# A change to a kernel

A Trainium2 kernel in raw Bass. Each change is traced through the code before it is run; then its result is given, and at the end why.

## The inputs

From the reference program:

~~~python
D_MODEL = 1024
BATCH = 1
SEQ = 512
DEPTH = 2
N_A = DEPTH // 2
N_B = DEPTH - N_A
H_A = 4
DK_A = D_MODEL // H_A
DV_A = 2 * DK_A
WIDTH_A = H_A * DV_A
CHUNK = 128
ROPE_BASE_A = 10000.0
H_B = 16
QK_NOPE = 128
QK_ROPE = 64
V_HEAD = 128
Q_LORA = 768
KV_LORA = 512
WIDTH_B = H_B * V_HEAD
Q_BLOCK = 128
ROPE_BASE_B = 10000.0
IN_A = H_A * DK_A * 2 + WIDTH_A + WIDTH_A
IN_B = Q_LORA + WIDTH_B
DEEPNORM_ALPHA = (2.0 * DEPTH) ** 0.25
DEEPNORM_BETA = (8.0 * DEPTH) ** -0.25
DEPTH_2 = 1
MIX_WIDTH = D_MODEL
POOL_WIDTH = MIX_WIDTH // 2
POOL_WINDOWS = (2, 4, 8, 16)
N_POOL_GROUPS = len(POOL_WINDOWS)
POOL_GROUP = POOL_WIDTH // N_POOL_GROUPS
NA_WIDTH = MIX_WIDTH - POOL_WIDTH
NA_HEAD_DIM = 64
NA_HEADS = NA_WIDTH // NA_HEAD_DIM
GRID_W = 64
WIN_ROWS = 8
WIN_COLS = 16
COL_BLOCK = 16
COL_BAND = 2 * WIN_COLS
N_COL_BLOCKS = GRID_W // COL_BLOCK
D_FF = 4 * D_MODEL
IN_WIDTH = POOL_WIDTH + 3 * NA_WIDTH
EPS = 1e-6
_drawn_inputs = setup_inputs
def setup_inputs(seed=0):
    out = dict(first_inputs(seed))
    for name, value in second_inputs(seed + 1).items():
        if name != "x":
            out[name + "_2"] = value
    return out
def setup_inputs(seed=0):
    import zlib
    import numpy as np
    out = dict(_drawn_inputs(seed))
    spreads = {}
    factors = {'b_q_norm': 8.0,
     'kv_norm': 8.0,
     'norm_mix_g_2': 4.723,
     'norm_mlp_g_2': 3.364,
     'final_g_2': 2.868}
    for name, (base, spread) in spreads.items():
        noise = np.random.default_rng([zlib.crc32(name.encode()), seed]).standard_normal(out[name].shape)
        drawn = base * np.exp(spread * noise) if base else spread * noise
        out[name] = __import__('jax').numpy.asarray(drawn.astype(out[name].dtype))
    for name, factor in factors.items():
        out[name] = (out[name] * factor).astype(out[name].dtype)
    return out
~~~

## The kernel

This version passes the check below. Parts that the changes do not touch are left out, as marked.

~~~python
from collections import namedtuple
from contextlib import ExitStack
import numpy as np
import concourse.bass as bass
from concourse import mybir
F32 = mybir.dt.float32
F32R = mybir.dt.float32r
BF16 = mybir.dt.bfloat16
ALU = mybir.AluOpType
ACT = mybir.ActivationFunctionType
AX = mybir.AxisListType.X
P = 128
SEQ = 512
# ... lines 14 to 20 left out
HA, DKA, DVA = 4, 256, 512
# ... lines 22 to 59 left out
PK = 4
# ... lines 61 to 70 left out
HALF = SEQ // 2
COL_CG, COL_QG, COL_PS = 0, KC, KC + KQ
COLS = COL_PS + 4
KT_AT = [0, 512, 896, 1152]
Q_ORDER = (3, 0, 2, 1)
TURNS = [(0, 3), (0, 0), (0, 2), (0, 1), (1, 3), (1, 2), (1, 1), (2, 3), (2, 2), (3, 3)]
TRI = 1280
LAST = ((0, 0), (1, 0), (0, 1), (2, 0), (2, 1), (3, 0), (3, 1))
SPLITS = 9
AQ, A_B11, AK, A_B21, A_B22, A_T1, A_T2, A_T3, A_T4 = range(9)
A_B12 = 9
A_PANEL = {AQ: 0, AK: 1, A_B11: 2, A_B21: 3, A_B12: 4, A_B22: 5}
BY_POOL = {AQ: 0, A_B11: 1, AK: 2, A_B21: 3, A_B22: 4}
BY_DVE = {A_T1: 0, A_T2: 1, A_T3: 2, A_T4: 3}
S_ORDER = (3, 2, 1, 0)
SUMS_AT = {(1, A_B11): (0,), (1, A_B22): (1, 2, 3), (2, A_B11): (4,), (2, A_B22): (5, 6), (3, A_B11): (7,)}
# ... lines 87 to 95 left out
        self.eng, self.sem, self.n, self.i, self.per = eng, sem, 0, 0, 0
# ... lines 97 to 106 left out
def program(nc, t, out):
    with ExitStack() as ctx:
# ... lines 109 to 113 left out
        def sem(name):
            return ctx.enter_context(nc.semaphore(name))
# ... lines 116 to 139 left out
        with ExitStack() as h:
            vs_b = sb("vs_b", [P, 2, 2, PK, HALF], F32R, h)
# ... lines 142 to 151 left out
        with ExitStack() as h:
# ... lines 153 to 159 left out
            gate = sb("gate", [P, TT, DVA], F32, h)
            s_hi = sb("s_hi", [P, TRI], F32R, h)
            s_lo = sb("s_lo", [P, TRI], F32R, h)
            decay = sb("decay", [P, SEQ], F32, h)
            rope_a = sb("rope_a", [P, 2, SEQ], F32, h)
            work = sb("work", [P, 4, SEQ], F32, h)
# ... lines 166 to 298 left out
        a_shi = sem("a_shi")
        a_slo = sem("a_slo")
# ... lines 301 to 306 left out
        a_m = sem("a_m")
# ... lines 308 to 313 left out
        b_cms = sem("b_cms")
        b_csd = sem("b_csd")
        b_crs = sem("b_crs")
        b_ctok = sem("b_ctok")
        b_ct = sem("b_ct")
        b_chi = sem("b_chi")
        b_clo = sem("b_clo")
        b_ql = sem("b_ql")
        b_qss = sem("b_qss")
        b_qms = sem("b_qms")
        b_qsd = sem("b_qsd")
        b_qrs = sem("b_qrs")
        b_qtok = sem("b_qtok")
        b_qtl = sem("b_qtl")
        b_qt = sem("b_qt")
        b_qhi = sem("b_qhi")
        b_qlo = sem("b_qlo")
        b_ktok = sem("b_ktok")
        b_kr = sem("b_kr")
        b_kr32 = sem("b_kr32")
        b_krhi = sem("b_krhi")
        b_krlo = sem("b_krlo")
        a_ld = (*landed, aux["ropeb"], aux["kr"])
# ... lines 337 to 342 stand in the diff
        m_qlo = sem("m_qlo")
        m_kv = sem("m_kv")
        m_kvhi = sem("m_kvhi")
        m_kvlo = sem("m_kvlo")
        m_s = sem("m_s")
        m_nb = sem("m_nb")
        m_exp = sem("m_exp")
        m_p = sem("m_p")
        m_t = sem("m_t")
        m_pthi = sem("m_pthi")
        m_ptlo = sem("m_ptlo")
        m_g = sem("m_g")
        m_th = sem("m_th")
        m_gt = sem("m_gt")
        m_o = sem("m_o")
        m_og = sem("m_og")
        l_mk = sem("l_mk")
        l_dup = sem("l_dup")
        l_w = sem("l_w")
        l_wl = sem("l_wl")
        l_v = sem("l_v")
        l_vt = sem("l_vt")
        l_u = sem("l_u")
# ... lines 366 to 477 left out
        ADD, SUB = ALU.add, ALU.subtract
# ... lines 479 to 486 left out
        A_STAGE = {AQ: 0, A_B22: 0, AK: 1, A_B12: 1, A_T3: 1, A_B11: 2, A_T1: 2, A_T2: 2, A_T4: 2, A_B21: 3}
        kept1 = grow[:, :].rearrange("p (a n) -> p a n", a=2)
        xt_k = xres[:, :, :].rearrange("p t (a n) -> p (t a) n", a=2)
        def a_staged(h, j):
            if j == A_B21:
                return (oT[:, 8:12, :] if h == 0 else gate[:, :, :]).rearrange("p a n -> p (a n)")
# ... lines 493 to 496 left out
        def a_operand(j):
            h, t = slice(0, HALF), slice(HALF, SEQ)
            return {A_B11: (xhi[:, 0:4, h], xlo[:, 0:4, h]), A_T1: (vs_a[:, 0, 0], vs_a[:, 0, 1]),
                    A_T2: (vs_a[:, 1, 0], vs_a[:, 1, 1]), A_T3: (vs_b[:, 0, 0], vs_b[:, 0, 1]),
                    A_B22: (vs_b[:, 1, 0], vs_b[:, 1, 1]), A_B21: (xhi[:, 4:8, h], xlo[:, 4:8, h]),
# ... lines 502 to 508 left out
        def _(sp):
# ... lines 510 to 516 left out
            for c, r in enumerate(FIRST_W):
# ... lines 518 to 523 left out
            for h in range(HA):
                if h == 0:
                    head_load(h, A_B11)
# ... lines 527 to 529 left out
                    head_load(h, AK)
                    head_load(h, A_B21)
                else:
                    sp.wait_ge(g_plo, 10 * h)
                    sp.wait_ge(g_sum, 3 + 4 * h - 1)
                    head_load(h, AQ)
                    sp.wait_ge(g_dlo, 8 * h - 2)
                    head_load(h, AK)
                    sp.wait_ge(g_dlo, 8 * h)
                    head_load(h, A_B11)
                sp.wait_ge(g_plo, 10 * h + 2)
                head_load(h, A_B22)
                if h:
                    sp.wait_ge(a_on, 4 * h)
                    head_load(h, A_B21)
# ... lines 545 to 554 left out
            sp.wait_ge(g_sum, 3 + 4 * HA - 1)
# ... lines 556 to 558 left out
            sp.wait_ge(a_m, 7 * HA)
# ... lines 560 to 620 left out
            def up_load(n):
# ... lines 622 to 629 left out
                to = up_set(n)[0]
                c, c2 = slice(512 * (i % 4), 512 * (i % 4) + 512), slice(1024 * (i % 2), 1024 * (i % 2) + 1024)
                if n % 2 == 0:
                    sp.dma_start(to[:, 0:512], t["usum"][0, i // 4, :, c]).then_inc(d_ld[(UA + n) % 3], 16)
                    sp.dma_start(to[:, 512:1536], t["w"][UP + 8 + i // 2, :, c2]).then_inc(d_ld[(UA + n) % 3], 16)
                else:
                    sp.dma_start(to[:, 0:512], t["w"][UP + 4 + i // 4, :, c]).then_inc(d_ld[(UA + n) % 3], 16)
                    sp.dma_start(to[:, 512:1024], t["usum"][1, i // 4, :, c]).then_inc(d_ld[(UA + n) % 3], 16)
# ... lines 638 to 650 left out
        def _(pool):
            def split_lo(p, width=PAN, n=0):
                for s in range(2):
# ... lines 654 to 656 left out
                    pool.tensor_tensor(lo[:, r], stage[p % 2][:, r], hi[:, r].bitcast(F32), ALU.subtract
                                       ).then_inc(w_lo, 1)
            def add_to_sum(st, i, g, src, copies, sums):
# ... lines 660 to 662 left out
                pool.dma_start(sum_panel(st, i, g), src, accum_op=ALU.add, max_dma_last_dim=8192).then_inc(t_sum, 16)
# ... lines 664 to 673 left out
            def up_sum(k, g):
                pool.wait_ge(t_copy, 16 * ((12, 20)[k] + 1))
                pool.dma_start(t["usum"][k, g, :, :], t["w"][UP + g, :, 0:PAN], accum_op=ALU.add, max_dma_last_dim=8192
                               ).then_inc(t_sum, 16)
            def weights_lo(st, d):
                hi, lo = seven_parts(st, d)
                for b in range(2):
                    r = slice(b * PAN // 2, (b + 1) * PAN // 2)
                    pool.wait_ge(d_thi, 2 * (st.at + d) + b + 1)
                    pool.tensor_tensor(lo[:, r], seven_stage(st, d)[:, r], hi[:, r].bitcast(F32), ALU.subtract
                                       ).then_inc(d_tlo, 1)
            def operand_lo(st, d):
                hi, lo = operand_parts(st, d)
                pool.wait_ge(d_shi, st.op + d + 1)
                pool.tensor_tensor(lo, operand(st, d), hi.bitcast(F32), ALU.subtract).then_inc(d_slo, 1)
            def head_lo(h, j):
                hi, lo = a_parts(h, j)
                for b in range(2):
                    r = slice(b * PAN // 2, (b + 1) * PAN // 2)
                    pool.wait_ge(g_hi, 2 * (SPLITS * h + j) + b + 1)
                    pool.tensor_tensor(lo[:, r], a_staged(h, j)[:, r], hi[:, r].bitcast(F32), ALU.subtract
                                       ).then_inc(g_plo, 1)
            for c, r in enumerate(FIRST_W):
# ... lines 697 to 705 stand in the diff
                            if i < 4:
                                sum_step(AO, i, (4, 8), 0)
                            else:
                                add_to_sum(AO, 1 if i < 6 else 3, i % 2, sum_panel(AO, 0 if i < 6 else 1, i % 2), 8,
                                           4 if i < 6 else 6)
            pool.wait_ge(g_plo, 10 * HA)
            pool.sem_inc(w_lo, 2 * B0 - 10 * HA)
            weights_lo(AO, 0)
            weights_lo(AO, 1)
            pool.wait_ge(t_sum, 16 * 8)
            pool.wait_ge(w_lo, 2 * (B0 + 1))
            for p in range(B0 + 1, M0 - 1):
                split_lo(p)
                up_sum(0, p - B0 - 1)
            split_lo(M0 - 1, PAN_R)
            up_sum(0, 3)
            for m in range(3 * PAIRS):
                split_lo(M0 + m, PANEL if m % 3 == 0 else PAN)
                if m < 3:
                    up_sum(1, m)
                elif m == 3:
                    up_sum(1, 3)
                if 3 <= m < 11:
# ... lines 729 to 736 left out
            def quarter(p, s):
                (hi, lo), r = parts(p), slice(s * PAN // 4, (s + 1) * PAN // 4)
                pool.wait_ge(w_hi, MORE + 2 * p + s // 2 + 1)
                last = pool.tensor_tensor(lo[:, r], stage[p % 2][:, r], hi[:, r].bitcast(F32), ALU.subtract)
                if s % 2:
                    last.then_inc(w_lo, 1)
            def band_lo(hp):
# ... lines 744 to 747 left out
                pool.tensor_tensor(nv_lo[:, b, :, :], nv[:, b, :, :], nv_hi[:, b, :, :].bitcast(F32), ALU.subtract
# ... lines 749 to 765 left out
            def up_lo(n, halves=(0, 1)):
                for b in halves:
# ... lines 768 to 770 left out
                    pool.tensor_tensor(lo[:, r], x[:, r], hi[:, r].bitcast(F32), ALU.subtract).then_inc(d_tlo, 1)
# ... lines 772 to 775 left out
            pool.tensor_tensor(up_s4, up_s2, up_x[:, 4:8, :], ALU.subtract).then_inc(d_sum, 2)
# ... lines 777 to 781 left out
        def _(pe):
# ... lines 783 to 860 left out
            def seven(st, d, blocks, dst=None, c0=0, c1=512, start=False):
                s_hi, s_lo = operand_parts(st, d)
# ... lines 863 to 865 left out
                for kk in range(PK):
                    if kk % 2 == 0:
                        pe.wait_ge(d_tlo, 2 * (st.at + d) + kk // 2 + 1)
                    for a in blocks:
                        r = slice(a * P, (a + 1) * P)
                        to = bank[st.banks[f][a]][:, c0:c1] if dst is None else dst
                        last = split_dots(pe, to, s_hi[:, kk, r], s_lo[:, kk, r], wh[:, kk, c0:c1], wl[:, kk, c0:c1],
# ... lines 873 to 891 left out
            def turned_product(h, j):
                wh, wl = [w.rearrange("p (k n) -> p k n", k=KX) for w in a_parts(h, j)]
                if h and j == AK:
                    pe.wait_ge(a_ot, 4 * h - 2)
                for m in range(2):
                    c = slice(m * P, (m + 1) * P)
                    for k in range(KX):
                        if m == 0 and k in (0, KX // 2):
                            head_need(h, j, k > 0)
                        last = split_dots(pe, (W if j == AQ else Y)[m][:, :], wh[:, k, c], wl[:, k, c], xhi[:, k, :],
                                          xlo[:, k, :], k == 0, k == KX - 1)
                    last.then_inc(a_qk, 1)
            def block_product(h, j, banks, onto=False):
# ... lines 905 to 913 left out
                last.then_inc(a_m, 1)
            X, W, Y, Z = bank[0:2], bank[2:4], bank[4:6], bank[6:8]
            def head(h):
                if h:
                    pe.wait_ge(a_c, 12 * h)
                block_product(h, A_B11, X)
                turned_product(h, AK)
                pe.wait_ge(a_k1, 2 * h + 2)
                block_product(h, A_B21, X, True)
                pe.wait_ge(a_q32, 4 * h + 3)
                if h == 0:
                    pe.wait_ge(vs_l, 1)
                block_product(h, A_B22, Y)
                pe.wait_ge(a_qklo, 4 * h + 4)
                if h:
                    pe.wait_ge(a_ot, 4 * h)
                for kt in S_ORDER:
                    for d in range(2):
                        r = slice(kt * P, (kt + 1) * P)
                        to = (W + Z)[kt][:, 0:SEQ - kt * P]
                        last = split_dots(pe, to, qk_hi[:, 2 + d, r], qk_lo[:, 2 + d, r],
                                          qk_hi[:, d, kt * P:], qk_lo[:, d, kt * P:], d == 0, d == 1)
                    last.then_inc(a_s, 1)
                pe.wait_ge(a_vlo, 4 * h + 2)
                if h == 0:
                    pe.wait_ge(vs_l, 2)
                block_product(h, A_T1, X)
                pe.wait_ge(a_dec, 4 * h + 2)
                if h == 0:
                    pe.wait_ge(vs_l, 3)
# ... lines 944 to 950 stand in the diff
                def inner(q, kts):
                    for kt in kts:
                        r = slice(KT_AT[kt] + (q - kt) * P, KT_AT[kt] + (q - kt + 1) * P)
                        last = split_dots(pe, B[q][:, :], s_hi[:, r], s_lo[:, r], v_hi[:, kt, :], v_lo[:, kt, :],
                                          kt == 0, kt == q)
                    if kt == q:
                        last.then_inc(a_o, 1)
                pe.wait_ge(a_slo, 4 * h + 4)
                pe.wait_ge(a_c, 12 * h + 6)
                inner(0, (0,))
                inner(1, (0, 1))
                inner(2, (0, 1))
                inner(3, (0, 1))
                pe.wait_ge(a_vlo, 4 * h + 3)
                inner(2, (2,))
                pe.wait_ge(a_vlo, 4 * h + 4)
                inner(3, (2, 3))
            def turn_head(h):
                pe.wait_ge(aux["const"], 48)
                pe.wait_ge(a_sc, 1 + 4 * h + 4)
                for j in range(VT):
                    for q in range(TT):
                        last = pe.transpose(B[j][:, q * P:(q + 1) * P], onorm[:, q, j * P:(j + 1) * P], ident[:, :])
# ... lines 974 to 990 left out
            for h in range(HA):
                head(h)
                if h + 1 < HA:
                    pe.wait_ge(a_gt, 4 * h + 4)
                    turned_product(h + 1, AQ)
# ... lines 996 to 1048 left out
            with pe.Fori(0, PAIRS // 2) as it:
                for s in range(2):
# ... lines 1051 to 1090 left out
                    def turn(e, i):
                        dst = [bank[1], bank[2], bank[3]] if e == 0 else [bank[2], bank[3], bank[4]]
                        kt, q = TURNS[i]
                        if i < 4:
                            pe.wait_ge(m_p, c(8, 4 * e + i + 1))
                        at = (q - kt) * P + (256 if kt == 3 else 0)
                        src = q * (q + 1) // 2 * P + kt * P
                        last = pe.transpose(dst[min(kt, 2)][:, at:at + P], prob[:, src:src + P], ident[:, :])
                        if i in (3, 6, 9):
                            last.then_inc(m_t, 1)
                    def attend(e, dst):
                        for kt in range(TT):
                            if kt < 3:
                                pe.wait_ge(m_ptlo, c(6, 3 * e + kt + 1))
                            r = slice(KT_AT[kt], KT_AT[kt] + SEQ - kt * P)
                            last = split_dots(pe, dst[:, kt * P:], vb_hi[:, kt, e * VH:(e + 1) * VH],
                                              vb_lo[:, kt, e * VH:(e + 1) * VH], pt_hi[:, r], pt_lo[:, r],
                                              kt == 0, kt == TT - 1)
# ... lines 1109 to 1326 left out
            for i in range(UPN):
                if i >= 2:
                    pe.wait_ge(u_r, i - 1)
                for k, f in enumerate(UP_TURN if i else UP_FIRST):
# ... lines 1331 to 1355 left out
        def _(act):
# ... lines 1357 to 1497 left out
            for c, x in enumerate(FIRST_X[0:3]):
                act.dma_start(xt_view[:, x, :], t["xT"][:, x, :]).then_inc(xt_ld[c], 16)
            for c, r in enumerate(FIRST_W):
# ... lines 1501 to 1508 left out
            X, W = bank[0:2], bank[2:4]
            def head_hi(h, j, ready, count):
                act.wait_ge(*ready)
                act.wait_ge(*count)
                for b in range(2):
                    r = slice(b * PAN // 2, (b + 1) * PAN // 2)
                    copy(a_parts(h, j)[0][:, r], a_staged(h, j)[:, r], g_hi)
            def operand_sum_hi(i, sums):
                act.wait_ge(vs_s, sums)
                src = (gate[:, 2:4, :], vs_2[:, :, :], gate[:, 0:2, :], onorm[:, 2:4, :])[i]
                copy((vs_a, vs_a, vs_b, vs_b)[i][:, i % 2, 0], src.rearrange("p t (a n) -> p (t a) n", a=2), vs_h)
            head_hi(0, A_B11, (a_ld[2], 16), (f_hi, 5))
            def head(h):
# ... lines 1522 to 1524 left out
                head_hi(h, AK, (a_ld[1], 32 * h + 16), (a_qk, 4 * h + 2))
                if h:
                    turned_out(h - 1)
                else:
                    head_hi(h, A_B21, (a_ld[3], 16), (a_m, 1))
                for m in range(2):
                    act.wait_ge(a_q32, 4 * h + (m + 1))
                    copy(qk_hi[:, m, :], work[:, m % 2 * 2, :], a_qkhi)
                if h == 0:
                    operand_sum_hi(3, 3)
                else:
                    head_hi(h, A_B21, (a_ld[3], 16 * h + 16), (a_m, 7 * h + 1))
                for a in range(2):
                    act.wait_ge(a_m, 7 * h + 1)
                    copy(kept1[:, a, :], X[a][:, :], a_k1)
                if h == 0:
                    operand_sum_hi(0, 3)
                    operand_sum_hi(1, 3)
                    operand_sum_hi(2, 4)
                head_hi(h, A_B22, (a_ld[0], 32 * h + 32), (a_qk, 4 * h + 4))
                for m in range(2, 4):
                    act.wait_ge(a_q32, 4 * h + (m + 1))
                    copy(qk_hi[:, m, :], work[:, m % 2 * 2, :], a_qkhi)
                for q in range(2):
                    act.wait_ge(a_m, 7 * h + 2)
# ... lines 1550 to 1556 stand in the diff
                    copy(s_hi[:, KT_AT[kt]:KT_AT[kt] + SEQ - kt * P], work[:, kt, 0:SEQ - kt * P], a_shi)
                if h == HA - 1:
# ... lines 1559 to 1565 stand in the diff
                def tanh(q):
                    if q < 2:
                        act.wait_ge(a_c, 12 * h + 9 + q)
                    else:
                        act.wait_ge(a_gt, 4 * h + q - 1)
                    act.activation(W[q % 2][:, :], gate[:, q, :], ACT.Tanh, scale=0.5).then_inc(a_th, 1)
                if h + 1 < HA:
                    head_hi(h + 1, AQ, (a_ld[0], 32 * h + 48), (a_m, 7 * h + 6))
                else:
                    act.wait_ge(a_m, 7 * h + 6)
                    weights_hi(AO, 0)
                    act.dma_start(xres[:, :, :], t["x"]).then_inc(aux["x"], 16)
                for q in range(TT):
                    tanh(q)
                for q in range(2, TT):
                    act.wait_ge(a_c, 12 * h + 9 + q)
                    copy(v_hi[:, q, :], kept1[:, q - 2, :], a_vhi)
                if h + 1 < HA:
                    head_hi(h + 1, A_B11, (a_ld[2], 16 * h + 32), (a_m, 7 * h + 7))
                else:
                    act.wait_ge(a_m, 7 * HA)
                    weights_hi(AO, 1)
                    operand_hi(AO, 2)
# ... lines 1589 to 1596 left out
                    act.wait_ge(a_t, 4 * h + j + 1)
                    copy(oT[:, 4 * h + j, :], B[j][:, :], a_ot)
            for h in range(HA):
                head(h)
            act.wait_ge(a_o, 4 * HA)
            act.dma_start(rows[:, :, :], t["ln"][0]).then_inc(aux["rows"], 16)
            for d in range(3, 14):
                if d == 3:
                    turned_out(HA - 1)
                rounded(AO, d)
            act.activation(eps[:, 2:3], eps[:, 0:1], ACT.Sqrt)
            norms(0, ln=0, scratch=gate[:, :, :].rearrange("p (t a) n -> p t (a n)", a=2), round_=1, next_panel=B0,
                  free=d_pe, free1=d_pe, done=AO.at + 13)
            act.wait_ge(n_x, TT)
            act.dma_start(wkr[:, :], t["wkr"]).then_inc(aux["kr"], 16)
            act.dma_start(mask[:, :], t["mask"]).then_inc(aux["kr"], 16)
            act.dma_start(rope_b[:, :, :], t["rope_b"]).then_inc(aux["ropeb"], 16)
            split_hi(B0 + 2, d_pe, AO.at + 14)
            act.wait_ge(aux["kr"], 16 * HA + 32)
            copy(wkr_hi[:, :], wkr[:, :], b_w)
            for q in range(TT):
                act.wait_ge(b_c, q + 1)
                act.activation(c_tok[:, q, :], E[q][:, :], ACT.Square, accum_out=small[:, 3, q:q + 1]
                               ).then_inc(b_css, 1)
            act.wait_ge(b_cms, 4 + 1)
            act.activation(small[:, 1, 0:TT], small[:, 0, 0:TT], ACT.Sqrt).then_inc(b_csd, 1)
            act.wait_ge(b_crs, 4 + 1)
            for q in range(TT):
                copy(c_tok[:, q, :], E[q][:, :], b_ctok, small[:, 2, q:q + 1])
            split_hi(B0 + 3, b_c, TT)
            for j in range(KC):
                act.wait_ge(b_ct, j + 1)
                copy(c_hi[:, j, :], E[j][:, :], b_chi, cols[:, COL_CG + j:COL_CG + j + 1])
            split_hi(B0 + 4, half_done, 2, PAN_R)
            for q in range(TT):
                act.wait_ge(b_ql, q + 1)
                act.activation(q_tok[:, q, 0:512], O[q][:, :], ACT.Square, accum_out=small[:, 3, 4 + q:5 + q]
                               ).then_inc(b_qss, 1)
            split_hi(M0, b_ql, TT, PANEL)
            for q in range(TT):
                act.wait_ge(b_ql, TT + q + 1)
                act.activation(q_tok[:, q, 512:768], E[q][:, 0:256], ACT.Square, accum_out=small[:, 3, q:q + 1]
                               ).then_inc(b_qss, 1)
                act.wait_ge(b_qms, q + 1)
                act.activation(small[:, 1, 4 + q:5 + q], small[:, 0, 4 + q:5 + q], ACT.Sqrt).then_inc(b_qsd, 1)
                act.wait_ge(b_qrs, q + 1)
                copy(q_tok[:, q, 0:512], O[q][:, :], b_qtok, small[:, 2, 4 + q:5 + q])
            for j in range(KQ):
                act.wait_ge(b_qt, j + 1)
                copy(ql_hi[:, j, :], bank[j][:, :], b_qhi, cols[:, COL_QG + j:COL_QG + j + 1])
            def pairs(it, last=False):
                for s in range(2):
                    n = 6 * it
# ... lines 1650 to 1674 left out
                    def exps(e):
                        for i, q in enumerate(Q_ORDER):
# ... lines 1677 to 1948 left out
        def _(dve):
            own = Own(dve, dv)
            def lo_of(dst, src, hi, signal):
                dve.tensor_tensor(dst, src, hi.bitcast(F32), ALU.subtract).then_inc(signal, 1)
            def lo_scaled(dst, src, scale, hi, signal):
                dve.scalar_tensor_tensor(out=dst, in0=src, scalar=scale, in1=hi.bitcast(F32), op0=ALU.mult,
                                         op1=ALU.subtract).then_inc(signal, 1)
            def combine(st, d):
                f, g = divmod(d, st.dq)
                a11, a21 = first_half(st, g)
                a12, a22 = second_half(st, g)
                x = combined(g)
                if f == 1:
                    ins = dve.tensor_tensor(x, a11, a21, ALU.subtract)
                elif f == 2:
                    ins = dve.tensor_tensor(a21, a22, a21, ALU.subtract)
                elif f == 3:
                    ins = dve.tensor_tensor(x, x, a22, ALU.add)
                elif f == 5:
                    ins = dve.tensor_tensor(x, x, a12, ALU.subtract)
# ... lines 1969 to 1971 left out
            def operand_lo(st, d):
                hi, lo = operand_parts(st, d)
                dve.wait_ge(d_shi, st.op + d + 1)
                lo_of(lo, operand(st, d), hi, d_slo)
            def remainders(st, d):
                operand_lo(st, d)
                for b in range(2):
                    r = slice(b * PAN // 2, (b + 1) * PAN // 2)
                    dve.wait_ge(d_thi, 2 * (st.at + d) + b + 1)
                    lo_of(seven_parts(st, d)[1][:, r], seven_stage(st, d)[:, r], seven_parts(st, d)[0][:, r], d_tlo)
# ... lines 1982 to 2049 left out
            def up_lo(n):
                for b, r in enumerate(up_halves(n)):
                    dve.wait_ge(d_thi, 2 * (UA + n) + b + 1)
                    x, hi, lo = up_set(n)
                    lo_of(lo[:, r], x[:, r], hi[:, r], d_tlo)
            def norms(ln=None, rms=None, gb=None, centred=None, result=None, round_=None, panel=None):
                def panel_lo():
                    hi, lo = parts(panel)
                    for s in range(2):
                        r = slice(s * PAN // 2, (s + 1) * PAN // 2)
                        dve.wait_ge(w_hi, MORE + 2 * panel + s + 1)
                        lo_of(lo[:, r], stage[panel % 2][:, r], hi[:, r], w_lo)
                def gather(q):
                    if ln is None:
                        for c in range(2):
# ... lines 2065 to 2067 left out
                            if c == 0:
                                own.mark(dve.tensor_tensor(xres[:, q, w], xres[:, q, w], y, ALU.add))
                            else:
                                own.settle()
                                dve.tensor_tensor(xres[:, q, w], xres[:, q, w], y, ALU.add).then_inc(n_x, 1)
# ... lines 2073 to 2087 left out
                    dve.tensor_scalar(small[:, 0, q:q + 1], mv[:, q, 0:1], mv[:, q, 1:2], -1.0 / DM, ALU.add,
                                      ALU.mult).then_inc(n_mu, 1)
                def centre(q):
                    dve.wait_ge(n_mu, TT * ln + q + 1)
                    own.mark(dve.scalar_tensor_tensor(out=centred[:, q, :], in0=xres[:, q, :],
                                                      scalar=small[:, 0, q:q + 1], in1=gb[:, 0, :], op0=ALU.add,
                                                      op1=ALU.mult))
                def shift(q):
# ... lines 2096 to 2098 left out
                    dve.scalar_tensor_tensor(out=xres[:, q, :], in0=centred[:, q, :], scalar=small[:, 2, q:q + 1],
                                             in1=gb[:, 1, :], op0=ALU.mult, op1=ALU.add).then_inc(n_x, 1)
# ... lines 2101 to 2106 left out
                def transposed(q):
                    for c in range(2):
                        dve.wait_ge(xt_hi, KX * round_ + (2 * q + c + 1 if round_ < 3 else 4 * q + 2 * c + 2))
                        lo_of(xlo[:, 4 * c:4 * c + 4, q * P:(q + 1) * P],
                              bank[2 * q + c][:, :].rearrange("p (k n) -> p k n", k=4),
                              xhi[:, 4 * c:4 * c + 4, q * P:(q + 1) * P], xt_lo)
                def second_lo(q):
                    dve.wait_ge(xt_hi, 3 * KX + (9, 11)[q - 2])
                    lo_of(xlo[:, 4:8, q * P:(q + 1) * P], bank[2 * q + 1][:, :].rearrange("p (k n) -> p k n", k=4),
                          xhi[:, 4:8, q * P:(q + 1) * P], xt_lo)
                def sum_lo(f, src, count):
                    dve.wait_ge(xt_hi, 3 * KX + count)
                    hi, lo = up_operand(f)
                    lo_of(lo, src, hi, xt_lo)
# ... lines 2121 to 2129 left out
                def s3(q):
                    dve.wait_ge(xt_hi, 3 * KX + (10, 12)[q - 2])
                    block_sum(up_s3, q, up_x[:, 0:4, (q - 2) * P:(q - 1) * P], turned(q, 0), SUB)
                def s2(q, done):
                    dve.wait_ge(xt_hi, 3 * KX + (9, 11)[q - 2])
                    block_sum(up_s2, q, turned(q, 1), up_s3[:, :, (q - 2) * P:(q - 1) * P], ADD, done)
                if ln is None:
# ... lines 2137 to 2148 left out
                    s3(2)
                    s2(2, 1)
                    second_lo(3)
                    s3(3)
                    s2(3, 3)
# ... lines 2154 to 2210 left out
            for k in range(KX):
                dve.wait_ge(xt_hi, k + 1)
                lo_of(xlo[:, k, :], xt_view[:, k, :], xhi[:, k, :], xt_lo)
            A, B, E, O = bank[0:4], bank[4:8], bank[0::2], bank[1::2]
            dve.wait_ge(aux["const"], 48)
            cos, sin = rope_a[:, 0, :], rope_a[:, 1, :]
            X, W, Y, Z = bank[0:2], bank[2:4], bank[4:6], bank[6:8]
            def rope(h, a):
                b0, b1 = [b[:, :] for b in (W, Y)[a]]
                dve.wait_ge(a_qk, 4 * h + (2 * a + 2))
                if a:
                    dve.wait_ge(a_qklo, 4 * h + 2)
                own.mark(dve.tensor_tensor(work[:, 0, :], b0, cos, ALU.mult))
                own.mark(dve.tensor_tensor(work[:, 1, :], b1, sin, ALU.mult))
                own.mark(dve.tensor_tensor(work[:, 2, :], b1, cos, ALU.mult))
                own.mark(dve.tensor_tensor(work[:, 3, :], b0, sin, ALU.mult))
                own.settle()
                dve.tensor_tensor(work[:, 0, :], work[:, 0, :], work[:, 1, :], ALU.subtract).then_inc(a_q32, 1)
                dve.tensor_tensor(work[:, 2, :], work[:, 2, :], work[:, 3, :], ALU.add).then_inc(a_q32, 1)
            def rope_lo(h, a):
                for m in range(2):
                    dve.wait_ge(a_qkhi, 4 * h + (2 * a + m + 1))
                    lo_of(qk_lo[:, 2 * a + m, :], work[:, 2 * m, :], qk_hi[:, 2 * a + m, :], a_qklo)
            def head_lo(h, j, b):
                hi, lo = a_parts(h, j)
# ... lines 2236 to 2251 stand in the diff
                src = (gate[:, 2:4, :], vs_2[:, :, :], gate[:, 0:2, :], onorm[:, 2:4, :])[i]
                dve.wait_ge(vs_h, n + 1)
                lo_of(to[:, 1], src.rearrange("p t (a n) -> p (t a) n", a=2), to[:, 0], vs_l)
            def decays(h, i):
                kt = S_ORDER[i]
                w = SEQ - kt * P
                dve.wait_ge(a_s, 4 * h + i + 1)
                dve.tensor_tensor(work[:, kt, 0:w], (W + Z)[kt][:, 0:w], decay[:, 0:w], ALU.mult).then_inc(a_dec, 1)
            def head(h):
                s0, s1, s2 = a_stage[2], a_stage[1], a_stage[0]
                def gates(q):
                    dve.wait_ge(a_th, 4 * h + q + 1)
                    dve.scalar_tensor_tensor(out=gate[:, q, :], in0=W[q % 2][:, :], scalar=1.0, in1=gate[:, q, :],
                                             op0=ALU.add, op1=ALU.mult).then_inc(a_gt, 1)
                def v_low(q, src):
                    dve.wait_ge(a_vhi, 4 * h + q + 1)
                    lo_of(v_lo[:, q, :], src, v_hi[:, q, :], a_vlo)
                def t1():
                    dve.wait_ge(a_ld[1], 32 * h + 32)
                    dve.wait_ge(g_plo, 10 * h + 4)
                    dve.tensor_tensor(s0, s1, s0, ALU.subtract).then_inc(g_sum, 1)
# ... lines 2273 to 2278 stand in the diff
                    for b in range(2):
                        r = slice(b * PAN // 2, (b + 1) * PAN // 2)
                        dve.wait_ge(g_hi, 2 * (SPLITS * h + j) + b + 1)
                        lo_of(lo[:, r], a_staged(h, j)[:, r], hi[:, r], g_plo)
# ... lines 2283 to 2304 stand in the diff
                    rope(h, 1)
                    plain_lo(A_B22)
                    rope_lo(h, 1)
                    for q in range(2):
                        v_low(q, X[q][:, :])
                    both(A_T1)
                dve.wait_ge(g_dlo, 8 * h + 2)
                dve.tensor_tensor(s0, s2, s0, ALU.subtract).then_inc(g_sum, 1)
                dve.wait_ge(aux["decay"], 16 * h + 16)
# ... lines 2314 to 2329 stand in the diff
                both(A_T3)
                dve.wait_ge(a_k1, 2 * h + 2)
                dve.wait_ge(a_m, 7 * h + 5)
                for a in range(2):
                    dve.tensor_tensor(kept1[:, a, :], kept1[:, a, :], Z[a][:, :], ALU.add).then_inc(a_c, 1)
                for a in range(2):
                    dve.wait_ge(a_c, 12 * h + a + 1)
# ... lines 2337 to 2342 stand in the diff
                dve.wait_ge(a_m, 7 * h + 6)
                for a in range(2):
                    dve.tensor_tensor(kept1[:, a, :], kept1[:, a, :], W[a][:, :], ALU.add).then_inc(a_c, 1)
                for a in range(2):
                    dve.tensor_tensor(gate[:, 2 + a, :], gate[:, 2 + a, :], W[a][:, :], ALU.add).then_inc(a_c, 1)
                gates(0)
                gates(1)
                dve.wait_ge(a_m, 7 * h + 7)
                for a in range(2):
                    dve.wait_ge(a_c, 12 * h + a + 7)
                    dve.tensor_tensor(kept1[:, a, :], kept1[:, a, :], X[a][:, :], ALU.add).then_inc(a_c, 1)
                for q in range(2, TT):
                    dve.wait_ge(a_c, 12 * h + 9 + q)
                    v_low(q, kept1[:, q - 2, :])
                if h == HA - 1:
                    operand_lo(AO, 0)
                    operand_lo(AO, 1)
                    combine(AO, 2)
                gates(2)
                gates(3)
                for q in range(TT):
                    dve.wait_ge(a_o, 4 * h + (q + 1))
                    own.mark(dve.bn_stats(stat[:, q, 0, :], B[q][:, :]))
# ... lines 2366 to 2370 left out
                dve.tensor_scalar(small[:, 0, 0:TT], mv[:, :, 1], LN_EPS, 4.0, ALU.add, ALU.mult).then_inc(a_var, 1)
# ... lines 2372 to 2374 left out
                for q in range(TT):
                    dve.scalar_tensor_tensor(out=onorm[:, q, :], in0=B[q][:, :], scalar=mv[:, q, 0:1],
                                             in1=gate[:, q, :], op0=ALU.subtract, op1=ALU.mult).then_inc(a_on, 1)
# ... lines 2378 to 2393 left out
            lo_of(wkr_lo[:, :], wkr[:, :], wkr_hi[:, :], b_wl)
            dve.wait_ge(b_css, TT)
            dve.tensor_scalar(small[:, 0, 0:TT], small[:, 3, 0:TT], 1.0 / KVLORA, RMS_EPS, ALU.mult, ALU.add
                              ).then_inc(b_cms, 1)
            dve.wait_ge(b_csd, 1)
            dve.reciprocal(small[:, 2, 0:TT], small[:, 1, 0:TT]).then_inc(b_crs, 1)
            dve.wait_ge(aux["ropeb"], 16 * HA + 16)
            def rotate(src, signal):
# ... lines 2402 to 2407 left out
                dve.tensor_tensor(rtmp[:, 0, :], rtmp[:, 0, :], rtmp[:, 1, :], ALU.add).then_inc(signal, 1)
# ... lines 2409 to 2411 left out
            for q in range(TT):
                dve.wait_ge(b_qss, TT + q + 1)
                own.mark(dve.tensor_tensor(small[:, 0, 4 + q:5 + q], small[:, 3, 4 + q:5 + q], small[:, 3, q:q + 1],
                                           ALU.add))
                own.settle()
                dve.tensor_scalar(small[:, 0, 4 + q:5 + q], small[:, 0, 4 + q:5 + q], 1.0 / QLORA, RMS_EPS, ALU.mult,
                                  ALU.add).then_inc(b_qms, 1)
# ... lines 2419 to 2433 left out
            for e in range(2):
                f, other = (slice(ROPE * x, ROPE * x + ROPE) for x in (e, 1 - e))
                lo_of(kr_lo[f, e, :], rtmp[f, 0, :], kr_hi[f, :], b_krlo)
                dve.memset(kr_lo[other, e, :].bitcast(F32), 0.0).then_inc(b_krlo, 1)
            dve.wait_ge(b_krlo, 4)
            def pairs(it, last=False):
                for s in range(2):
# ... lines 2441 to 2445 left out
                    lo_of(qn_lo[:, 0, :], bank[4][:, :], qn_hi[:, 0, :], m_qlo)
                    for e in range(2):
                        f, other = (slice(ROPE * x, ROPE * x + ROPE) for x in (e, 1 - e))
                        dve.wait_ge(m_qhi, c(4, e + 2))
                        lo_of(qr[other, e, :], rtmp[f, 0, :], qr[f, e, :], m_qlo)
                    dve.wait_ge(m_qhi, c(4, 4))
                    lo_of(qn_lo[:, 1, :], bank[5][:, :], qn_hi[:, 1, :], m_qlo)
                    for m in range(2):
                        dve.wait_ge(m_kvhi, c(4, m + 1))
                        lo_of(kn_lo[:, m, :], bank[m][:, :], kn_hi[:, m, :], m_kvlo)
                    for m in range(2):
                        dve.wait_ge(m_kvhi, c(4, m + 3))
                        lo_of(vb_lo[:, 2 * m:2 * m + 2, :].rearrange("p t n -> p (t n)"), bank[2 + m][:, :],
                              vb_hi[:, 2 * m:2 * m + 2, :].rearrange("p t n -> p (t n)"), m_kvlo)
                    def softmax(e):
                        for i, q in enumerate(Q_ORDER):
# ... lines 2462 to 2464 left out
                            if q == 0:
                                own.mark(dve.tensor_tensor(q0sum[:, :], bank[4][:, P:2 * P], added, ALU.add))
# ... lines 2467 to 2469 left out
                            dve.tensor_tensor_reduce(bank[4 + q][:, 0:w], bank[4 + q][:, 0:w], added,
                                                     scale=-SCALE_B, scalar=-MASKED, op0=ALU.add, op1=ALU.min,
                                                     accum_out=sm[:, 1, x:x + 1]).then_inc(m_nb, 1)
                        for i, q in enumerate(Q_ORDER):
# ... lines 2474 to 2480 left out
                    def turned(e, b):
                        r = slice((0, 512, 896)[b], (512, 896, 1280)[b])
                        dve.wait_ge(m_pthi, c(6, 3 * e + b + 1))
                        lo_of(pt_lo[:, r], bank[1 + e + b][:, 0:r.stop - r.start], pt_hi[:, r], m_ptlo)
                    def gates(m):
                        dve.wait_ge(m_th, c(2, m + 1))
                        dve.scalar_tensor_tensor(out=gt[:, m, :], in0=gt[:, m, :], scalar=1.0, in1=bank[0][:, :],
                                                 op0=ALU.add, op1=ALU.mult).then_inc(m_gt, 1)
# ... lines 2489 to 2526 left out
            lo_of(wp_lo[:, :, :], wp[:, :, :], wp_hi[:, :, :], l_wl)
# ... lines 2528 to 2533 left out
            def pooled(g, first=0, last=4):
# ... lines 2535 to 2538 left out
                for level in range(g + 1):
# ... lines 2540 to 2544 left out
                    if first <= level < last:
                        own.mark(dve.tensor_tensor(dst[:, lo:hi], src[:, lo - back:hi - back],
                                                   src[:, lo + ahead:hi + ahead], ALU.add))
# ... lines 2548 to 2554 left out
                dve.scalar_tensor_tensor(out=win[:, 0, 0:SEQ], in0=dst[:, PAD:PAD + SEQ], scalar=1.0 / WINDOWS[g],
                                         in1=u, op0=ALU.mult, op1=ALU.subtract).then_inc(l_pool, 1)
            def pooled_lo(g):
                dve.wait_ge(l_phi, g + 1)
                lo_of(pool_lo[:, :], win[:, 0, 0:SEQ], pool_hi[:, :], l_plo)
            def queries(hp):
                z = nz[hp % 2]
                for e in range(2):
                    f, other = (slice(DHN * x, DHN * x + DHN) for x in (e, 1 - e))
                    dve.wait_ge(l_qhi, 4 * hp + e + 1)
                    lo_of(by_block(z[other, 0, e, :]), from_rows(bank[0][f, :]), by_block(z[f, 0, e, :]), l_qlo)
# ... lines 2566 to 2578 left out
            def turned(m):
# ... lines 2580 to 2582 left out
                lo_of(npt_lo[:, m % 2, :], bank[6 + m % 2][:, :], npt_hi[:, m % 2, :], e_tlo)
            def mixed_lo(kk):
                dve.wait_ge(ar_h, kk + 1)
                hi, lo = mixed_hl[kk]
                lo_of(lo, mixed_in[kk], hi, ar_l)
            def row_lo(p, s):
                (hi, lo), r = parts(p), slice(s * PAN // 4, (s + 1) * PAN // 4)
                dve.wait_ge(w_hi, MORE + 2 * p + s // 2 + 1)
                last = dve.tensor_tensor(lo[:, r], stage[p % 2][:, r], hi[:, r].bitcast(F32), ALU.subtract)
# ... lines 2592 to 2601 left out
            for i in range(NS + 2):
                if i < NS:
# ... lines 2604 to 2608 left out
                    for e in range(2):
                        s = bank[4 + i % 2][:, e * 256:(e + 1) * 256].rearrange("p (r c) -> p r c", r=ROWS)
                        dve.tensor_tensor_reduce(s, s, bias[:, 2 * hp + e, :, at:at + BAND], scale=-1.0,
                                                 scalar=-MASKED, op0=ALU.add, op1=ALU.min,
# ... lines 2613 to 2702 left out
            dve.tensor_tensor(xres[:, q, 0:512], xres[:, q, 0:512], bank[DN.banks[6][1]][:, :], ALU.add).then_inc(n_x, 1)
            dve.wait_ge(n_x, 4 * TT)
            dve.wait_ge(d_end, 5)
            dve.tensor_tensor(xres[:, q, 256:512], xres[:, q, 256:512], bank[0][:, 0:256], ALU.add).then_inc(n_x, 1)
            dve.wait_ge(r_ss, 3 * TT + 1)
            own.mark(dve.tensor_scalar(small[:, 0, 0:1], small[:, 3, 0:1], small[:, 3, 1:2], 1.0 / DM, ALU.add, ALU.mult))
            own.settle()
            dve.tensor_scalar(small[:, 0, 0:1], small[:, 0, 0:1], RMS_EPS, None, ALU.add).then_inc(z_g, 1)
# ... lines 2711 to 2720 left out
def kernel(**inputs):
# ... lines 2722 to 2800 left out
    for g, wd in enumerate(WINDOWS):
# ... lines 2802 to 2819 left out
~~~

## The check

Each version is built for the chip and then run in the instruction-level simulator with its race detector on. The run must end, and the outputs must be finite and agree with the reference within bounds. A version can fail by a data race, a semaphore race, a deadlock, NaN or inf, wrong values, a read of memory that it has not written, or a refusal by the build. The simulator fills memory that was never written with NaN and refuses most reads of bytes that still belong to an earlier tile.

## Change 1, to the kernel above

~~~diff
--- before.py
+++ after.py
@@ -337,6 +337,7 @@
         g_hi, g_plo, g_dlo, g_sum = w_hi, w_lo, b_wl, f_lo
         a_sc, a_c, a_k1 = zeros, b_kr, b_krhi
         vs_s, vs_h, vs_l = b_w, b_cms, b_crs
+        vs_third = sem("vs_third")
         m_q = sem("m_q")
         m_qr32 = sem("m_qr32")
         m_qhi = sem("m_qhi")
@@ -697,9 +698,12 @@
                 pool.wait_ge(f_hi, c + 1)
                 pool.tensor_tensor(wlo[0][:, r], stage[0][:, r], whi[0][:, r].bitcast(F32), ALU.subtract
                                    ).then_inc(g_plo if c >= 3 else f_lo, 1)
+            pool.wait_ge(vs_h, 4)
+            pool.tensor_tensor(vs_b[:, 0, 1], gate[:, 0:2, :].rearrange("p t (a n) -> p (t a) n", a=2),
+                               vs_b[:, 0, 0].bitcast(F32), ALU.subtract).then_inc(vs_third, 1)
             for h in range(HA):
                 for j in BY_POOL:
-                    if (h, j) not in ((0, AQ), (0, A_B21)) and j != A_B22:
+                    if h and j != A_B22:
                         head_lo(h, j)
                     if j in (A_B22, A_B11):
                         for i in SUMS_AT.get((h, j), ()):
@@ -944,7 +948,7 @@
                 block_product(h, A_T2, Z)
                 pe.wait_ge(a_dec, 4 * h + 4)
                 if h == 0:
-                    pe.wait_ge(vs_l, 4)
+                    pe.wait_ge(vs_third, 1)
                 block_product(h, A_T3, W)
                 pe.wait_ge(a_c, 12 * h + 4)
                 block_product(h, A_T4, X)
@@ -1550,7 +1554,7 @@
                     copy(v_hi[:, q, :], X[q][:, :], a_vhi)
                 head_hi(h, A_T1, (g_sum, 3 + 4 * h + 1), (a_m, 7 * h + 2))
                 copy_step(h, 0)
-                head_hi(h, A_T2, (g_sum, 3 + 4 * h + 3), (a_m, 7 * h + 3))
+                head_hi(h, A_T2, (g_sum, 3 + 4 * h + (3 if h else 2)), (a_m, 7 * h + 3))
                 copy_step(h, 1)
                 for i, kt in enumerate(S_ORDER):
                     act.wait_ge(a_dec, 4 * h + i + 1)
@@ -1559,7 +1563,7 @@
                     act.wait_ge(a_ot, 4 * h)
                     operand_hi(AO, 0)
                     operand_hi(AO, 1)
-                head_hi(h, A_T3, (g_sum, 3 + 4 * h + 2), (a_m, 7 * h + 4))
+                head_hi(h, A_T3, (g_sum, 3 + 4 * h + (2 if h else 3)), (a_m, 7 * h + 4))
                 copy_step(h, 2)
                 head_hi(h, A_T4, (g_sum, 3 + 4 * h + 4), (a_m, 7 * h + 5))
                 copy_step(h, 3)
@@ -2236,16 +2240,15 @@
                 r = slice(b * PAN // 2, (b + 1) * PAN // 2)
                 dve.wait_ge(g_hi, 2 * (SPLITS * h + j) + b + 1)
                 lo_of(lo[:, r], a_staged(h, j)[:, r], hi[:, r], g_dlo)
-            def operand_sums():
+            def operand_sum(i):
                 s1, s3, s2, s4 = [x.rearrange("p t (a n) -> p (t a) n", a=2) for x in (
                     gate[:, 2:4, :], gate[:, 0:2, :], vs_2[:, :, :], onorm[:, 2:4, :])]
                 a11, a12, a21, a22 = (xt_k[:, k:k + 4, r] for r in (slice(0, HALF), slice(HALF, SEQ)) for k in (0, 4))
-                dve.tensor_tensor(s1, a21, a22, ALU.add).then_inc(vs_s, 1)
-                dve.wait_ge(vs_s, 1)
-                dve.tensor_tensor(s2, s1, a11, ALU.subtract).then_inc(vs_s, 1)
-                dve.wait_ge(vs_s, 2)
-                dve.tensor_tensor(s4, a12, s2, ALU.subtract).then_inc(vs_s, 1)
-                dve.tensor_tensor(s3, a11, a21, ALU.subtract).then_inc(vs_s, 1)
+                if i in (2, 4):
+                    dve.wait_ge(vs_s, i // 2)
+                to, x, y, op = ((s1, a21, a22, ALU.add), (s2, s1, a11, ALU.subtract), (s3, a11, a21, ALU.subtract),
+                                (s4, a12, s2, ALU.subtract))[i - 1]
+                dve.tensor_tensor(to, x, y, op).then_inc(vs_s, 1)
             def operand_sum_lo(n):
                 i = (3, 0, 1, 2)[n]
                 to = (vs_a, vs_a, vs_b, vs_b)[i][:, i % 2]
@@ -2273,6 +2276,12 @@
                 def t3():
                     dve.wait_ge(a_ld[0], 32 * h + 32)
                     dve.tensor_tensor(s1, s2, s1, ALU.subtract).then_inc(g_sum, 1)
+                def scores_lo():
+                    for i, kt in enumerate(S_ORDER):
+                        w = SEQ - kt * P
+                        dve.wait_ge(a_shi, 4 * h + i + 1)
+                        lo_of(s_lo[:, KT_AT[kt]:KT_AT[kt] + w], work[:, kt, 0:w],
+                              s_hi[:, KT_AT[kt]:KT_AT[kt] + w], a_slo)
                 def plain_lo(j):
                     dve.wait_ge(g_plo, 10 * h + 2 * BY_POOL[j])
                     hi, lo = a_parts(h, j)
@@ -2283,22 +2292,28 @@
                 def both(j):
                     for b in range(2):
                         head_lo(h, j, b)
-                rope(h, 0)
                 if h == 0:
-                    operand_sums()
+                    operand_sum(1)
+                    plain_lo(A_B11)
+                    operand_sum(2)
+                    plain_lo(AK)
+                    rope(h, 0)
+                    operand_sum(4)
+                    operand_sum(3)
                     plain_lo(A_B21)
                     operand_sum_lo(0)
                     rope_lo(h, 0)
+                    operand_sum_lo(1)
                     rope(h, 1)
                     plain_lo(A_B22)
                     rope_lo(h, 1)
                     for q in range(2):
                         v_low(q, X[q][:, :])
                     t1()
-                    operand_sum_lo(1)
+                    operand_sum_lo(2)
                     both(A_T1)
-                    t3()
                 else:
+                    rope(h, 0)
                     rope_lo(h, 0)
                     t1()
                     t3()
@@ -2314,16 +2329,13 @@
                 dve.wait_ge(a_qklo, 4 * h + 4)
                 for i in range(TT):
                     decays(h, i)
-                if h == 0:
-                    operand_sum_lo(2)
-                dve.wait_ge(g_sum, 3 + 4 * h + 3)
+                dve.wait_ge(g_sum, 3 + 4 * h + (3 if h else 2))
                 both(A_T2)
                 if h == 0:
-                    operand_sum_lo(3)
-                for i, kt in enumerate(S_ORDER):
-                    w = SEQ - kt * P
-                    dve.wait_ge(a_shi, 4 * h + i + 1)
-                    lo_of(s_lo[:, KT_AT[kt]:KT_AT[kt] + w], work[:, kt, 0:w], s_hi[:, KT_AT[kt]:KT_AT[kt] + w], a_slo)
+                    t3()
+                    dve.wait_ge(vs_third, 1)
+                else:
+                    scores_lo()
                 dve.wait_ge(a_ld[3], 16 * h + 16)
                 dve.wait_ge(g_dlo, 8 * h + 4)
                 dve.tensor_tensor(s0, a_staged(h, A_B21), s0, ALU.subtract).then_inc(g_sum, 1)
@@ -2337,6 +2349,8 @@
                     dve.tensor_tensor(gate[:, 2 + a, :], kept1[:, a, :], X[a][:, :], ALU.add).then_inc(a_c, 1)
                 dve.wait_ge(g_sum, 3 + 4 * h + 4)
                 both(A_T4)
+                if h == 0:
+                    scores_lo()
                 for a in range(2):
                     dve.wait_ge(a_c, 12 * h + a + 3)
                     dve.tensor_tensor(gate[:, a, :], gate[:, 2 + a, :], Y[a][:, :], ALU.add).then_inc(a_c, 1)
~~~

### Trace

**Step 1. The hunks in order.**
- Semaphores: adds `vs_third`. The aliases `vs_s, vs_h, vs_l = b_w, b_cms, b_crs` stay.
- Pool: waits `vs_h >= 4`, writes `vs_b[:, 0, 1]` from `gate[:, 0:2]`, increments `vs_third`; head 0 loses its pool splits of A_B11 and AK.
- PE: before `A_T3` of head 0, `vs_third >= 1` replaces `vs_l >= 4`.
- ACT: `A_T2` waits `g_sum` 5 and `A_T3` waits 6 in head 0, swapped from before.
- DVE `operand_sums()` becomes `operand_sum(i)`; buffers `gate`, `vs_2`, `onorm`, semaphore `vs_s`.
- DVE `scores_lo` is now a function.
- DVE head 0 start: sums and `plain_lo(A_B11)`, `plain_lo(AK)` interleave with `rope`; `operand_sum_lo(1)` and `operand_sum_lo(2)` move; `t3()` leaves this block.
- DVE after the decays: `operand_sum_lo(2)` and `(3)` go; `t3()` and a wait on `vs_third` come in for head 0.
- DVE: `scores_lo()` of head 0 runs after `both(A_T4)`.

**Step 2. `g_plo` in head 0.** The pool's first loop increments `g_plo` only for `c >= 3`. The length of FIRST_W is not printed, but `(f_hi, 5)` fits five pieces, hence 2 increments. `plain_lo(j)` waits `10 * h + 2 * BY_POOL[j]`: A_B11 waits 2 and leaves 4, AK waits 4 and leaves 6, A_B21 waits 6 and leaves 8, A_B22 waits 8 and leaves 10. The total of 10 is kept, so head 1's `sp.wait_ge(g_plo, 10 * h)` still fits. Pool increments for head 1 first need `g_hi >= 19`, which comes after all of head 0's hi copies. No mixing of increments shows.

**Step 3. Can the early `plain_lo` calls block?** A_B11 needs `g_hi` 3 and 4, which ACT makes in `head_hi(0, A_B11, (a_ld[2], 16), (f_hi, 5))`. AK needs `g_hi` 5 and 6, and ACT waits `a_qk >= 2` for these, given by the first turned product on PE. That product uses AQ, whose remainders come from the pool's first loop, ahead of the pool's new wait. DVE then enters `rope(0, 0)`, also on `a_qk >= 2`. No cycle.

**Step 4. The operand sums.** Call order is 1, 2, 4, 3. Sum 1 brings `vs_s` to 1; sum 2 waits 1 and brings 2; sum 4 waits 2 and brings 3; sum 3 brings 4. The tuple at `i - 1` gives s1, s2, s3, s4 for 1, 2, 3, 4, so index 3 in the call is s3 and index 4 is s4. ACT's `operand_sum_hi(3, 3)` reads `onorm`, written by the third increment; `operand_sum_hi(2, 4)` reads `gate[:, 0:2]`, written by the fourth. Each matches. The Trainium skill's page on VectorE says a same-engine read after write needs a semaphore, and the waits at 1 and 2 supply it. Whether another user holds `gate` or `vs_2` before `rope` is in left-out lines and is not judged.

**Step 5. The pool's new subtraction.** ACT copies in the order 3, 0, 1, 2, so `vs_h` 4 marks the write of `vs_b[:, 0, 0]`. That copy had waited `vs_s >= 4`, so `gate[:, 0:2]` is complete. All operands are in SBUF, legal for GpSimd. Does DVE overwrite `gate[:, 0:2]` too early? Its printed writes there come after `dve.wait_ge(vs_third, 1)`. PE reads that operand in A_T3 behind `vs_third`. Closed. The pool does nothing else for head 0, since SUMS_AT has no key with 0, so its new wait holds nobody up: `vs_h` 4 needs only ACT, DVE and PE's `a_m` 1.

**Step 6. The PE waits on `vs_l`.** `operand_sum_lo(n)` maps n = 0, 1, 2 to i = 3, 0, 1: `vs_b[:, 1]` for A_B22 at 1, `vs_a[:, 0]` for A_T1 at 2, `vs_a[:, 1]` for A_T2 at 3. Correct. The final value of `vs_l` in this phase is now 3, where it was 4.

**Step 7. The `g_sum` order.** It starts at 3. In head 0, `t1` makes 4, the T2 difference 5, `t3` 6, the T4 difference 7. ACT waits 4 for T1, 5 for T2, 6 for T3, 7 for T4. The T2 difference no longer follows `t3`'s wait on `a_ld[0]`, but `plain_lo(A_B22)` already waited for a hi copy behind `(a_ld[0], 32)`. SP waits 3 + 4 - 1 = 6 before loading AQ of head 1 over stage 0; at 6 both reads of `s2` are done. Closed by the `t3` increment.

**Step 8. Late `scores_lo`.** PE's `inner` waits `a_slo >= 4` and `a_c >= 6`. DVE reaches `scores_lo` after `both(A_T4)`, which needs ACT's T4 copy at `a_m >= 5`, that is after A_T2. ACT's four `s_hi` copies precede its T3 copy in program order, so `a_shi` arrives. PE reaches A_T4 on `a_c >= 4`, made by the four additions before `both(A_T4)`. The `work` sections are not rewritten before head 1's `rope`. No cycle and no overwrite.

**Step 9. What else counts on `b_crs`?** `vs_l` is `b_crs`, so its total carries into the later phase. ACT has `act.wait_ge(b_crs, 4 + 1)` before the `c_tok` scaling copies. The one printed later producer before it is `dve.reciprocal(small[:, 2, 0:TT], small[:, 1, 0:TT]).then_inc(b_crs, 1)`. Before the change: 4 operand remainders plus 1 made 5. Now: 3 plus 1 makes 4. The fourth remainder increments `vs_third` instead, and no hunk adds a compensating increment or alters the wait. Could a left-out line add one? The old sum was exactly 5 from the printed increments, and the constant is written as `4 + 1`.

**Step 10. The sibling aliases.** `b_cms` is `vs_h`: still four ACT copies, plus one from DVE, meets `act.wait_ge(b_cms, 4 + 1)`. `b_w` is `vs_s`: still 4. Only `b_crs` falls short.

**Step 11. Consequence.** ACT stops at `b_crs >= 5` with the value at 4. The printed `c_tok` copies that increment `b_ctok` never run, and neither do `b_chi`, `b_qss` and the rest. DVE's `dve.wait_ge(b_qss, TT + q + 1)` then never passes. The run cannot end.

**Step 12. Weighing.** The printed head 0 reordering holds on races, values and counts. The shortfall on the reused semaphore occurs on every schedule. The remaining doubt is left-out users of `gate` or `vs_2` in the early phase, which could give a race first. The forecast is a hang at the compressed-latent norm.

Verdict before the run: it deadlocks (chance of passing: 3 in 100).

### Result

The version deadlocked.

~~~text
DeadlockException: Deadlock detected!
simulate(): machine quiescent with 58 timeline(s) still parked — deadlock:
  core 0 I-10643: parked on SemWait { wait: SyncWait { sync_type: semaphore, id: 176, ant_name: Some("b_chi"), wait_mode: sem_ge_imm, wait_value: Some(1), wait_reg: None }, receive_overhead_ns: 7 }
  core 0 I-154: parked on SemWait { wait: SyncWait { sync_type: semaphore, id: 108, ant_name: Some("w_lo"), wait_mode: sem_ge_imm, wait_value: Some(56), wait_reg: None }, receive_overhead_ns: 0 }
  core 0 I-3024: parked on SemWait { wait: SyncWait { sync_type: semaphore, id: 174, ant_name: Some("b_ctok"), wait_mode: sem_ge_imm, wait_value: Some(4), wait_reg: None }, receive_overhead_ns: 29 }
[cut]
~~~

## Trying a fix

Step 9 found this fault. The message shows `b_ctok` waited at 4 and `b_chi` at 1, both downstream of ACT's `act.wait_ge(b_crs, 4 + 1)`. `b_crs`, alias `vs_l`, now ends at 3 plus 1. The wait's constant has to count three remainders, since the fourth signals `vs_third`.

~~~diff
--- before.py
+++ after.py
@@ -1625,5 +1625,5 @@
             act.wait_ge(b_cms, 4 + 1)
             act.activation(small[:, 1, 0:TT], small[:, 0, 0:TT], ACT.Sqrt).then_inc(b_csd, 1)
-            act.wait_ge(b_crs, 4 + 1)
+            act.wait_ge(b_crs, 3 + 1)
             for q in range(TT):
                 copy(c_tok[:, q, :], E[q][:, :], b_ctok, small[:, 2, q:q + 1])
~~~

Three remainders and the `dve.reciprocal` increment give 4, so ACT passes only after `small[:, 2, 0:TT]` is written. The wait stays exact: 3 alone does not satisfy it. `b_cms` and `b_w` keep their totals. The risk is another user of `b_crs`, or an early user of `gate` or `vs_2`, in left-out lines. The run reached the latent norm, so head 0 ended without a reported race, which makes passing likely. Chance of passing: 88 in 100.

The patched version passed the check.

The pass confirms that a count of 4 on `b_crs` lets the norm run, and with it the printed reordering of head 0 in the simulator; the patched version was not run on a chip. The patch cures the fault: the wait again includes the increment of `dve.reciprocal`. It gives up no overlap and no part of the change. The sibling wait on `b_cms` rightly keeps `4 + 1`, and the printed lines show no other place to mend.

## Why change 1 failed

The rule comes from the code: a `wait_ge` passes only when the increments on its semaphore reach its constant, and under an alias the increments of the earlier use count too. Before the change, four remainders through `operand_sum_lo` and the one increment of `dve.reciprocal` met the constant exactly. A chip running the failing code would hang too (not run).

The trace in hindsight. The forecast was right, by the real cause. Step 9 decided it, and step 11 follows its consequences.

Step 5 is false in "`vs_h` 4 needs only ACT, DVE and PE's `a_m` 1": before the last operand copy, ACT also waits for the loads on `a_ld[1]` and `a_ld[3]`, which SP issues. This is harmless.

Step 2's two increments rest on the unprinted length of `FIRST_W`; step 3's early AQ product stands in left-out lines. The patched version's pass settles, for the simulator, the doubts about `gate` and `vs_2`; the failing run, in which the `4 + 1` was not reached, rules out an unseen compensating increment.

To carry over. When a change adds, removes or moves an increment on an aliased semaphore, recount the total under every alias and compare it with each later wait on that semaphore.
